# Two attention layers, a mixing layer and a feed-forward block

A Trainium2 kernel in Tile, and a series of changes to it. Each change is traced through the code, then its result is given.

The kernel keeps 512 tokens as sixteen channel blocks of `[128, 512]` and splits float32 operands of its projections into a high and a low float32r part, so that `mm3` forms a product from three matmuls. Weights stream through `wpool`, which has three slots each for `wraw`, `wh` and `wl`, while PSUM is shared out as banks by tag in every phase. Statistics, attention and recurrent work are written as Python generators: `later` queues them, and `tick`, called twice in each `proj_chunk`, traces one step of each between projection matmuls. Vector and Scalar evacuate banks and, with GpSimd, do the elementwise work, and DMAs start from the Sync queue. Order comes from dependences recorded as instructions are traced, from slot releases, and from a few `issue_after` edges.

## The inputs

The reference program's inputs, by name, type and shape:

~~~text
x: float32 [1, 512, 2048]
norm_g: float32 [2, 2048]
w_in: float32 [2, 2048, 2048]
w_out: float32 [2, 512, 2048]
diff_lam: float32 [1, 4, 32]
diff_subln_g: float32 [1, 64]
final_norm_g: float32 [2048]
pre_mix_norm_2: float32 [1, 2048]
w_in_2: float32 [1, 2048, 5640]
gdn_conv_w_2: float32 [1, 4, 1536]
gdn_a_log_2: float32 [1, 4]
gdn_dt_bias_2: float32 [1, 4]
gdn_norm_w_2: float32 [1, 128]
lru_conv_w_2: float32 [1, 4, 512]
lru_conv_b_2: float32 [1, 512]
lru_wa_2: float32 [1, 8, 64, 64]
lru_ba_2: float32 [1, 8, 64]
lru_wx_2: float32 [1, 8, 64, 64]
lru_bx_2: float32 [1, 8, 64]
lru_lambda_2: float32 [1, 512]
sgu_ln_w_2: float32 [1, 512]
sgu_ln_b_2: float32 [1, 512]
sgu_ws_2: float32 [1, 4, 128, 128]
sgu_b_2: float32 [1, 4, 128]
sconv_w_2: float32 [1, 3, 512]
grp_norm_w_2: float32 [1, 3, 512]
w_out_2: float32 [1, 2048, 2048]
post_mix_norm_2: float32 [1, 2048]
pre_ffn_norm_2: float32 [1, 2048]
ffn_up_2: float32 [1, 2048, 11264]
ffn_conv_w_2: float32 [1, 3, 11264]
ffn_conv_b_2: float32 [1, 11264]
ffn_down_2: float32 [1, 5632, 2048]
post_ffn_norm_2: float32 [1, 2048]
~~~

## The kernel

This version passes the check below. Parts that the changes do not touch are left out, as marked.

~~~python
import math
from contextlib import ExitStack
import concourse.bass as bass
import concourse.tile as tile
from concourse import mybir
F32 = mybir.dt.float32
F32R = mybir.dt.float32r
AF = mybir.ActivationFunctionType
OP = mybir.AluOpType
AX = mybir.AxisListType
PSUM = bass.MemoryType.PSUM
DRAM = bass.MemoryType.DRAM
S = 512
D = 2048
KB = 16
EPS = 1e-6
NEG = -1e30
FF = 5632
NH = FF // 128
GRP = 4
LAMBDA_INIT = 0.8 - 0.6 * math.exp(-0.3 * 1)
PV = {}
# ... lines 23 to 31 left out
NPV = _n
NPV0 = PV["fconv"][0]
CS = {}
# ... lines 35 to 41 left out
NCS = _n
NCS0 = CS["ntri"][0]
def build(tc, a, out, stop=None, dbg=None):
    nc = tc.nc
    V, T, A, G, SP = nc.vector, nc.tensor, nc.scalar, nc.gpsimd, nc.sync
    ctx = ExitStack()
    def tpool(**kw):
        return tc.tile_pool(reuse_waits="tile", **kw) if kw.get("space") != DRAM else tc.tile_pool(**kw)
    consts = ctx.enter_context(tpool(name="consts", bufs=1))
    xpool = ctx.enter_context(tpool(name="xpool", bufs=1))
    wpool = ctx.enter_context(tpool(name="wpool", bufs=3))
    SM = [None]
    def sm(shape, name, bufs=4):
        return SM[0].tile(shape, F32, name=name, bufs=bufs)
    def phase_small(stack, name):
        SM[0] = stack.enter_context(tpool(name=name, bufs=4))
    dram = ctx.enter_context(tpool(name="dram", bufs=1, space=DRAM))
    pv = consts.tile([128, NPV0], F32, name="pv")
    cs = consts.tile([128, NCS0], F32, name="cs")
    SP.dma_start(pv, a["pv"][:, :NPV0])
    def vec(name, i=0, n=1):
        o = PV[name][0] + i
        return pv[:, o:o + n]
    def cst(name):
        o, w = CS[name]
        return cs[:, o:o + w]
    ones = consts.tile([128, 2], F32, name="ones")
    V.memset(ones, 1.0)
    mhalf = consts.tile([128, 16], F32, name="mhalf")
    V.memset(mhalf, -0.5)
    rb = consts.tile([128, S], F32, name="rb")
    accA = consts.tile([128, S], F32, name="accA")
    accB = consts.tile([128, S], F32, name="accB")
    XH = [xpool.tile([128, S], F32R, name=f"xh{k}") for k in range(KB)]
    XL = [xpool.tile([128, S], F32R, name=f"xl{k}") for k in range(KB)]
    x2d = dram.tile([KB, 128, S], F32, name="x2d")
    x3d = dram.tile([KB, 128, S], F32, name="x3d")
    def split(h, l, src, scale=None):
        if scale is None:
            A.activation(h, src, AF.Copy)
            V.tensor_tensor(l, src, h, op=OP.subtract)
        else:
            A.activation(h, src, AF.Copy, scale=scale)
            V.scalar_tensor_tensor(l, src, scale, h, op0=OP.mult, op1=OP.subtract)
    def wload(src, n=1024):
        raw = wpool.tile([128, 1024], F32, name="wraw")
        SP.dma_start(raw[:, :n], src)
        wh = wpool.tile([128, 1024], F32R, name="wh")
        wl = wpool.tile([128, 1024], F32R, name="wl")
        split(wh[:, :n], wl[:, :n], raw[:, :n])
        return wh, wl
    def mm3(ps, lh, ll, rh, rl, start, stop):
        T.matmul(ps, lh, rh, start=start, stop=False)
        T.matmul(ps, lh, rl, start=False, stop=False)
        T.matmul(ps, ll, rh, start=False, stop=stop)
    fill = []
    def later(g):
        fill.append(g)
    def tick():
        for g in list(fill):
            if next(g, fill) is fill:
                fill.remove(g)
    def drain():
        while fill:
            tick()
    def finish(g):
        for _ in g:
            pass
        if g in fill:
            fill.remove(g)
    def proj_chunk(ps, wd, m, c, hook=None, w=None):
        wh, wl = w or wload(wd[m, :, c * 1024:(c + 1) * 1024])
        for i in range(8):
            k = 8 * c + i
            s = slice(i * 128, (i + 1) * 128)
            mm3(ps, wh[:, s], wl[:, s], XH[k], XL[k], k == 0, k == KB - 1)
            if hook:
                hook(k)
            if i % 4 == 3:
                tick()
    def proj(pp, wd, m, hook=None):
        ps = pp("pj")
        for c in range(2):
            proj_chunk(ps, wd, m, c, hook)
        return ps
    def banks(stack, name, tags):
        pool = stack.enter_context(tpool(name=name, bufs=1, space=PSUM))
        def alloc(tag):
            return pool.tile([128, S], F32, name=f"{name}_{tag}", tag=tag, bufs=tags[tag])
        return alloc
    def accumulate(acc, sq, first):
        if first:
            return sq
        V.tensor_tensor(acc, acc, sq, op=OP.add)
        return acc
    def tok_sum(ps, sq, w=4, first=True, last=True):
        for j in range(w):
            T.matmul(ps[:, j:j + 1], sq[:, j * 128:(j + 1) * 128], ones[:, 0:1],
                     start=(first and j == 0), stop=last, skip_group_check=True)
    def rsq(r, ps, mean, w=4):
        v = sm([128, 16], "rsv")
        V.tensor_scalar(v[:, :w], ps, mean, EPS, op0=OP.mult, op1=OP.add)
        G.tensor_tensor(r, v[:, :w], mhalf[:, :w], op=OP.pow)
    def bcast(ps, r, w=4):
        for j in range(w):
            T.transpose(ps[:, j * 128:(j + 1) * 128], r[:, j:j + 1].to_broadcast([128, 128]), cst("ident"))
    def rms_tok(pp, tag, sq, n):
        ps = pp(tag)
        tok_sum(ps, sq)
        r = sm([128, 4], "rtok")
        rsq(r, ps[:, :4], 1.0 / n)
        return r
    def rms_row(pp, tag, sq, n, dst):
        r = rms_tok(pp, tag, sq, n)
        yield
        yield
        ps = pp(tag)
        bcast(ps, r)
        A.activation(dst, ps, AF.Copy)
    def to_tok(pp, tag, src, dst):
        yield
        ps = pp(tag)
        for j in range(4):
            T.transpose(ps[:, j * 128:(j + 1) * 128], src[:, j * 128:(j + 1) * 128], cst("ident"))
        A.activation(dst, ps, AF.Copy)
    HALF = [(i + 16) % 32 for i in range(32)]
    res = ExitStack()
    rp_ = res.enter_context(tpool(name="res", bufs=1))
    XR = [rp_.tile([128, S], F32, name=f"xr{k}") for k in range(KB)]
    def attn_layer(layer):
        P = ExitStack()
        phase_small(P, f"l{layer}s")
        p1 = P.enter_context(tpool(name=f"l{layer}a", bufs=1))
        nsc = 2 if layer == 0 else 3
        pp = banks(P, f"l{layer}p", {"pj": 3, "sc": nsc, "tr": 4 - nsc, "po": 1})
        wd = a["w_in"][layer]
        def tmp(w=S):
            return p1.tile([128, S], F32, name="t", tag="t", bufs=10 if layer == 0 else 8)[:, :w]
        cosr = p1.tile([128, S], F32, name="cosr")
        sinr = p1.tile([128, S], F32, name="sinr")
        tab = p1.tile([128, S], F32, name="tab")
        yT = [p1.tile([128, S], F32, name=f"yT{k}") for k in range(4)]
        def tables():
            SP.dma_start(cosr, a["cos"][layer])
            SP.dma_start(sinr, a["sin"][layer])
            SP.dma_start(tab, a["tab"][layer])
        if layer == 0:
            ps0 = [pp("pj") for m in range(3)]
            w0 = []
            for m in range(3):
                w0.append([wpool.tile([128, 1024], F32 if n == "wraw" else F32R, name=n) for n in ("wraw", "wh", "wl")])
            for piece in (slice(0, 256), slice(256, 1024)):
                for m in range(3):
                    SP.dma_start(w0[m][0][:, piece], wd[m, :, piece])
                    if piece.start == 0 and m < 2:
                        SP.dma_start(XR[m], a["xT"][m])
                for m in range(3):
                    split(w0[m][1][:, piece], w0[m][2][:, piece], w0[m][0][:, piece])
                if piece.start == 0:
                    split(XH[0], XL[0], XR[0], vec("norm_g0", 0))
            w1 = []
            for k in range(2, KB):
                SP.dma_start(XR[k], a["xT"][k])
                if k in (8, 12):
                    m = (k - 8) // 4
                    raw = wpool.tile([128, 1024], F32, name="wraw")
                    SP.dma_start(raw, wd[m, :, 1024:2048])
                    w1.append((raw, [[p1.tile([128, S], F32R, name=f"qk{m}{c}{n}") for n in "hl"] for c in range(2)]))
            for k in range(KB):
                if k > 0:
                    split(XH[k], XL[k], XR[k], vec("norm_g0", k))
                if k in (9, 13):
                    raw, hl = w1[(k - 9) // 4]
                    for c in range(2):
                        split(*hl[c], raw[:, c * S:(c + 1) * S])
                if k < 8:
                    for m in range(3):
                        c = slice(k * 128, (k + 1) * 128)
                        mm3(ps0[m], w0[m][1][:, c], w0[m][2][:, c], XH[k], XL[k], k == 0, False)
            wh, wl = wload(wd[2, :, 1024:2048])
            SP.dma_start(cs, a["cs"][:, :NCS0])
            tables()
            tab2 = p1.tile([128, S], F32, name="tab2")
            SP.dma_start(tab2, a["tab"][1])
            for k in range(KB):
                sq = accA if k == 0 else tmp()
                A.activation(sq, XR[k], AF.Square)
                accumulate(accA, sq, k == 0)
            stat = rms_row(pp, "po", accA, D, rb)
            for m in range(3):
                for k in range(8, KB):
                    if m < 2:
                        h, l = w1[m][1][(k - 8) // 4]
                        c = slice((k % 4) * 128, (k % 4 + 1) * 128)
                    else:
                        h, l = wh, wl
                        c = slice((k - 8) * 128, (k - 7) * 128)
                    mm3(ps0[m], h[:, c], l[:, c], XH[k], XL[k], False, k == KB - 1)
                    if (m, k) in ((1, 11), (2, 8)):
                        next(stat)
                    elif (m, k) == (2, 10):
                        finish(stat)
            ready = {m: ps0[m] for m in range(3)}
        else:
            R = {}
            for n in ("ident", "ntri", "nones", "nmask"):
                R[n] = p1.tile([128, 128], F32R, name=n + "R")
                raw = tmp(128)
                SP.dma_start(raw, a["cs"][:, CS[n][0]:CS[n][0] + 128])
                V.tensor_copy(R[n], raw)
            identR, ntriR, nonesR, nmaskR = R["ident"], R["ntri"], R["nones"], R["nmask"]
            tables()
            stat = rms_row(pp, "po", accA, D, rb)
            later(stat)
            ready = {0: proj(pp, wd, 0)}
        finish(stat)
        V.tensor_tensor(cosr, cosr, rb, op=OP.mult)
        V.tensor_tensor(sinr, sinr, rb, op=OP.mult)
        if layer == 1:
            lf = tmp(128).rearrange("p (a b) -> p a b", a=4)
            SP.dma_start(lf, bass.AP(tensor=a["diff_lam"].tensor, offset=a["diff_lam"].offset,
# ... lines 263 to 269 left out
            nlam = p1.tile([128, 1], F32, name="nlam")
            V.tensor_scalar(nlam, le[:, 1:2], le[:, 0:1], LAMBDA_INIT, op0=OP.subtract, op1=OP.subtract)
            gscale = p1.tile([128, 1], F32, name="gscale")
            V.tensor_scalar(gscale, vec("subln"), 1.0 - LAMBDA_INIT, None, op0=OP.mult)
        def rope_evac(ps, h, l):
            sh = tmp()
            V.stream_shuffle(sh, ps, HALF)
            t1 = tmp()
            V.tensor_tensor(t1, ps, cosr, op=OP.mult)
            V.tensor_tensor(sh, sh, sinr, op=OP.mult)
            V.tensor_tensor(t1, t1, sh, op=OP.add)
            split(h, l, t1)
        def plain_evac(ps, h, l, scale):
            t1 = tmp()
            V.scalar_tensor_tensor(t1, ps, scale, rb, op0=OP.mult, op1=OP.mult)
            split(h, l, t1)
        def qkv(pair):
            b = pair % 2
            out_ = []
            for part in range(3):
                m = 3 * pair + part
                ps = ready.get(m) or proj(pp, wd, m)
                if part == 2:
                    t1 = tmp()
                    V.tensor_tensor(t1, ps, rb, op=OP.mult)
                    v = p1.tile([128, S], F32, name=f"v{b}")
                    later(to_tok(pp, "tr", t1, v))
                    out_.append(v)
                    continue
                h = p1.tile([128, S], F32R, name=f"qk{part}{b}h")
                l = p1.tile([128, S], F32R, name=f"qk{part}{b}l")
# ... lines 301 to 306 left out
        def scores(q, k, rows, qb):
            W = (qb + 1) * 128
            qs = slice(qb * 128, W)
            scs = [pp("sc") for r in rows]
            for n, (i, j) in enumerate(((0, 0), (0, 1), (1, 0))):
                for sc, r in zip(scs, rows):
                    T.matmul(sc[:, :W], q[i][r, qs], k[j][r, :W], start=(n == 0), stop=(n == 2))
            return scs
        def softmax_exp(sc, qb, scale, den, tb):
            W = (qb + 1) * 128
            e = tmp()
            mx = sm([128, 1], "mx")
            V.tensor_tensor_reduce(e[:, :W], sc[:, :W], tb[:, S - W:], 1.0, -3e38, OP.add, OP.max, mx)
            nm = sm([128, 1], "nm")
            V.tensor_scalar(nm, mx, -scale, None, op0=OP.mult)
            A.activation(e[:, :W], e[:, :W], AF.Exp, bias=nm, scale=scale, accum_out=den)
            return e
        def transposed(e, qb):
            W = (qb + 1) * 128
            tr = pp("tr")
            for j in range(qb + 1):
                T.transpose(tr[:, j * 128:(j + 1) * 128], e[:, j * 128:(j + 1) * 128], cst("ident"))
            pt = tmp()
            A.activation(pt[:, :W], tr[:, :W], AF.Copy)
            return pt
        def pv_mm(po, pt, v, hh, qb):
            for j in range(qb + 1):
                T.matmul(po[:, qb * 128 + hh * 64:qb * 128 + hh * 64 + 64], pt[:, j * 128:(j + 1) * 128],
                         v[:, j * 128 + hh * 64:j * 128 + hh * 64 + 64], start=(j == 0), stop=(j == qb))
        def y_scale(qb, po, r):
            yt = p1.tile([128, 128], F32, name="yt", bufs=4)
            V.tensor_tensor(yt.rearrange("p (h d) -> p h d", h=2),
                            po[:, qb * 128:(qb + 1) * 128].rearrange("p (h d) -> p h d", h=2),
                            r[:, :, None].to_broadcast([128, 2, 64]), op=OP.mult)
            return yt
        def y_channels(pair, qb, yt):
            tr = pp("tr")
            T.transpose(tr[:, :128], yt, cst("ident"))
            A.activation(yT[pair][:, qb * 128:(qb + 1) * 128], tr[:, :128], AF.Copy)
        def softmax_attention(pair, q, k, v, tb):
            po = pp("po")
            U = [{} for qb in range(4)]
            def s0(qb):
                U[qb]["den"] = sm([128, 2], "den")
                scs = scores(q, k, [slice(0, 64), slice(64, 128)], qb)
                U[qb]["e"] = [softmax_exp(scs[hh], qb, 0.125, U[qb]["den"][:, hh:hh + 1], tb) for hh in range(2)]
            def s1(qb):
                U[qb]["pt"] = [transposed(e, qb) for e in U[qb]["e"]]
            def s2(qb):
                for hh in range(2):
                    pv_mm(po, U[qb]["pt"][hh], v, hh, qb)
                rd = sm([128, 2], "rd")
                V.reciprocal(rd, U[qb]["den"])
                U[qb]["yt"] = y_scale(qb, po, rd)
            def s3(qb):
                y_channels(pair, qb, U[qb]["yt"])
            for step in ([(s0, 0)], [], [(s1, 0), (s0, 1)], [(s2, 0)], [(s3, 0), (s1, 1), (s0, 2)], [(s2, 1)],
                         [(s3, 1), (s1, 2), (s0, 3)], [(s2, 2)], [(s3, 2), (s1, 3)], [(s2, 3)], [(s3, 3)]):
                for f, qb in step:
                    f(qb)
                yield
        def diff_attention(pair, q, k, v):
            scale = 1.0 / math.sqrt(32.0)
            po = pp("po")
            E, PT, R, YT = {}, {}, {}, {}
            def s0(u):
                qb, hh = divmod(u, 2)
                W = (qb + 1) * 128
                den = sm([128, 2], "den")
                scs = scores(q, k, [slice(hh * 64 + i * 32, hh * 64 + i * 32 + 32) for i in range(2)], qb)
                es = [softmax_exp(scs[i], qb, scale, den[:, i:i + 1], tab) for i in range(2)]
                rd = sm([128, 2], "rd")
                V.reciprocal(rd, den)
# ... lines 380 to 384 left out
            def s1(u):
                PT[u] = transposed(E[u], u // 2)
            def s2(u):
                qb, hh = divmod(u, 2)
                pv_mm(po, PT[u], v, hh, qb)
                if hh:
                    ss = sm([128, 2], "oss")
                    for i in range(2):
                        sq = tmp(64)
                        A.activation(sq, po[:, qb * 128 + i * 64:qb * 128 + i * 64 + 64], AF.Square,
                                     accum_out=ss[:, i:i + 1])
                    R[qb] = sm([128, 2], "or")
                    rsq(R[qb], ss, 1.0 / 64, w=2)
            def s3(u):
                if u % 2:
                    YT[u // 2] = y_scale(u // 2, po, R[u // 2])
            def s4(u):
                if u % 2:
                    y_channels(pair, u // 2, YT[u // 2])
            stages = (s0, s1, s2, s3, s4)
            for step in range(8 + len(stages) - 1):
                for n in reversed(range(len(stages))):
                    if 0 <= step - n < 8:
                        stages[n](step - n)
                yield
        def stick_breaking(pair, q, k, v):
            po = pp("po")
            def logits(hh):
                r = slice(hh * 64, hh * 64 + 64)
                zA, zB, zC = pp("sc"), pp("sc"), pp("sc")
# ... lines 415 to 422 left out
                for s in (3, 2, 1, 0):
                    W = S - 128 * s
                    e = tmp(W)
                    A.activation(e, z[s], AF.Abs)
                    A.activation(e, e, AF.Exp, scale=-1.0)
                    u = tmp(W)
                    V.tensor_scalar(u, e, 1.0, None, op0=OP.add)
                    V.scalar_tensor_tensor(e, u, -1.0, e, op0=OP.add, op1=OP.subtract)
                    A.activation(u, u, AF.Ln)
                    V.tensor_tensor(u, u, e, op=OP.subtract)
                    V.scalar_tensor_tensor(u, z[s], 0.0, u, op0=OP.max, op1=OP.add)
                    if s == 0:
                        ph, pl = tmpr(W), tmpr(W)
                    else:
                        ph = p1.tile([128, W], F32R, name=f"sph{s}")
                        pl = p1.tile([128, W], F32R, name=f"spl{s}")
                    split(ph, pl, u)
                    sp[s] = (ph, pl)
                return z, sp
            def weights(s, z, sp):
                for j in range(3, s, -1):
                    o = 128 * (j - s)
                    for part in sp[j]:
                        T.matmul(z[s][:, o:], nonesR, part, start=False, stop=False, skip_group_check=True)
                T.matmul(z[s], ntriR, sp[s][0], start=False, stop=False, skip_group_check=True)
                T.matmul(z[s], ntriR, sp[s][1], start=False, stop=True, skip_group_check=True)
                e = p1.tile([128, S - 128 * s], F32, name=f"at{s}")
                A.activation(e, z[s], AF.Exp)
                return e
            def values(hh, at):
                for qb in range(4):
                    o = po[:, qb * 128 + hh * 64:qb * 128 + hh * 64 + 64]
                    for s in range(qb + 1):
                        T.matmul(o, at[s][:, (qb - s) * 128:(qb - s + 1) * 128],
                                 v[:, s * 128 + hh * 64:s * 128 + hh * 64 + 64], start=(s == 0), stop=(s == qb))
# ... lines 458 to 471 left out
            for qb in range(4):
                yt = p1.tile([128, 128], F32, name="yt", bufs=4)
# ... lines 474 to 478 left out
        def tmpr(w):
            return p1.tile([128, S], F32R, name="tr_", tag="t", bufs=10 if layer == 0 else 8)[:, :w]
# ... lines 481 to 488 left out
        YH, YL = [], []
        for b in range(4):
# ... lines 491 to 508 left out
            for lst, hl in ((YH, "h"), (YL, "l")):
                lst.append(p1.tile([128, S], F32R, name=f"y{b}{hl}", tag=f"qk{b % 2}{b // 2}{hl}"))
# ... lines 511 to 513 left out
        if layer == 1:
            gg = p1.tile([128, 16], F32, name="gg")
            V.tensor_tensor(gg, vec("final_g", 0, 16), vec("pre_mix", 0, 16), op=OP.mult)
        wo = {}
        def out_mm(ps, m, ks):
            if m // 2 not in wo:
                wo[m // 2] = wload(a["w_out"][layer][m // 2])
            wh, wl = wo[m // 2]
            for k in ks:
                s = slice((m % 2 * 4 + k) * 128, (m % 2 * 4 + k + 1) * 128)
                mm3(ps, wh[:, s], wl[:, s], YH[k], YL[k], k == 0, k == 3)
# ... lines 525 to 527 left out
        for mp in range(8):
            for mi in range(2):
# ... lines 530 to 533 left out
                else:
                    ps = pp("pj")
                    out_mm(ps, m, range(4))
                V.tensor_tensor(XR[m], ps, XR[m], op=OP.add)
# ... lines 538 to 541 left out
                sc = vec("norm_g1", m) if layer == 0 else gg[:, m:m + 1]
                split(XH[m], XL[m], XR[m], sc)
                sq = accA if m == 0 else tmp()
                A.activation(sq, XR[m], AF.Square)
                accumulate(accA, sq, m == 0)
        if layer == 1:
            early = [wload(a["w_in2"][c // 2, :, c % 2 * 1024:c % 2 * 1024 + 1024]) for c in range(3)]
            for m in range(KB):
                sq = accB if m == 0 else tmp()
                A.activation(sq, XR[m], AF.Square, scale=vec("final_g", m))
                accumulate(accB, sq, m == 0)
        P.close()
        return last if layer == 0 else early
    last = attn_layer(0)
    if stop in ("x1", "y1"):
        res.close()
        ctx.close()
        return
    with tc.issue_after(last.ins):
        pre = A.preload_act_table_set("natural_log_exp_and_others")
    with tc.issue_after(pre.ins):
        early = attn_layer(1)
    res.close()
    if stop in ("x2", "y2"):
        ctx.close()
        return
    rc = consts.tile([128, 4], F32, name="rc")
    rf = consts.tile([128, 4], F32, name="rf")
    P = ExitStack()
    phase_small(P, "m1s")
    p1 = P.enter_context(tpool(name="m1", bufs=1))
    pt = P.enter_context(tpool(name="mt", bufs=1))
    pp = banks(P, "mp", {"pj": 3, "gp": 4, "op": 1})
    def gps():
        return pp("gp")
    wd = a["w_in2"]
    def norms():
        st = gps()
        tok_sum(st, accA)
        rsq(rf, st[:, :4], 1.0 / D)
        yield
        st = gps()
        tok_sum(st, accB)
        rf2 = sm([128, 4], "rf2")
        V.tensor_tensor(rf2, rf, rf, op=OP.mult)
        V.tensor_tensor(rf2, rf2, st[:, :4], op=OP.mult)
        r2 = sm([128, 4], "r2")
        rsq(r2, rf2, 1.0 / D)
        V.tensor_tensor(rc, rf, r2, op=OP.mult)
        yield
        bc = gps()
        bcast(bc, rc)
        A.activation(rb, bc, AF.Copy)
    def tmp(tag="t", bufs=5, w=S):
        return pt.tile([128, w], F32, name=tag, tag=tag, bufs=bufs)
    stat = norms()
    ready = {}
    for n in range(4):
        if n % 2 == 0:
            ready[n // 2] = ps = pp("pj")
        if n == 2:
            later(stat)
        proj_chunk(ps, wd, n // 2, n % 2, w=early[n] if n < 3 else None)
    finish(stat)
    braw = p1.tile([128, 16, 8], F32, name="braw")
    SP.dma_start(braw, a["w_ba"])
    bhl = p1.tile([128, 16, 16], F32R, name="bhl")
    split(bhl[:, :, 0:8], bhl[:, :, 8:16], braw)
    bta = p1.tile([128, 4, 8], F32, name="bta")
    ps = gps()
    for k in range(KB):
        T.matmul(ps[:16, :], bhl[:, k, :], XH[k], start=(k == 0), stop=False, skip_group_check=True)
        T.matmul(ps[:8, :], bhl[:, k, 0:8], XL[k], start=False, stop=(k == KB - 1), skip_group_check=True)
    bac = p1.tile([16, S], F32, name="bac", tag="vb_")
    A.activation(bac, ps[:16, :], AF.Copy)
    def softplus(dst, y, shape):
        e = sm(shape, "spe" + str(shape[1:]))
        A.activation(e, y, AF.Abs)
        A.activation(e, e, AF.Exp, scale=-1.0)
        d = sm(shape, "spd" + str(shape[1:]))
        V.tensor_scalar(d, e, 2.0, None, op0=OP.add)
        V.reciprocal(d, d)
        V.tensor_tensor(e, e, d, op=OP.mult)
        V.tensor_tensor(d, e, e, op=OP.mult)
        q = sm(shape, "spq" + str(shape[1:]))
        V.tensor_scalar(q, d, 2.0 / 19, 2.0 / 17, op0=OP.mult, op1=OP.add)
        for c in (15, 13, 11, 9, 7, 5, 3, 1):
            V.tensor_tensor(q, q, d, op=OP.mult)
            V.tensor_scalar(q, q, 2.0 / c, None, op0=OP.add)
        V.tensor_tensor(q, q, e, op=OP.mult)
        V.scalar_tensor_tensor(dst, y, 0.0, q, op0=OP.max, op1=OP.add)
    alog = p1.tile([128, 8], F32, name="alog")
    SP.dma_start(alog, bass.AP(tensor=a["ad"].tensor, offset=a["ad"].offset, ap=[[0, 128], [1, 8]]))
    beta = p1.tile([128, 4, 4], F32, name="beta")
    gg_ = p1.tile([128, 4, 4], F32, name="ggd")
    gc = p1.tile([128, 16], F32, name="gc")
    ekg = p1.tile([128, 16], F32, name="ekg")
    ckb = p1.tile([128, 16], F32, name="ckb")
    gl = p1.tile([128, 2, 16], F32, name="gl")
    def gates():
# ... lines 642 to 645 left out
        p16 = ps[:, :64].rearrange("p (a b) -> p a b", a=4)
        A.activation(bta, p16[:, :, 8:16], AF.Copy)
        V.tensor_tensor(bta, p16[:, :, 0:8], bta, op=OP.add)
        V.tensor_tensor(bta, bta, rc[:, :, None].to_broadcast([128, 4, 8]), op=OP.mult)
        A.activation(beta, bta[:, :, 0:4], AF.Exp, scale=-1.0)
        V.tensor_scalar(beta, beta, 1.0, None, op0=OP.add)
        V.reciprocal(beta, beta)
        ya = sm([128, 4, 4], "ya")
        V.tensor_tensor(ya, bta[:, :, 4:8], alog[:, None, 4:8].to_broadcast([128, 4, 4]), op=OP.add)
        softplus(gg_, ya, [128, 4, 4])
        ea = sm([128, 4], "ea")
        A.activation(ea, alog[:, 0:4], AF.Exp)
        V.tensor_scalar(ea, ea, -1.0, None, op0=OP.mult)
        V.tensor_tensor(gg_, gg_, ea[:, None, :].to_broadcast([128, 4, 4]), op=OP.mult)
        gf = gg_.rearrange("p a b -> p (a b)")
        yield
        yield
        ps = gps()
        T.matmul(ps[:, 0:16], cst("tri64"), gf, start=True, stop=True)
        T.matmul(ps[:, 16:32], cst("blk64"), gf, start=True, stop=True)
        T.matmul(ps[:, 32:48], cst("blk64")[:, 0:1].to_broadcast([128, 128]), gf, start=True, stop=True)
        T.matmul(ps[:, 48:64], cst("blk64")[:, 64:65].to_broadcast([128, 128]), gf, start=True, stop=True)
        V.tensor_copy(gc, ps[:, 0:16])
        V.tensor_tensor(ekg, ps[:, 16:32], gc, op=OP.subtract)
        A.activation(ekg, ekg, AF.Exp)
        A.activation(gl.rearrange("p a b -> p (a b)"), ps[:, 32:64], AF.Exp)
        A.activation(ckb, gc, AF.Exp)
        V.tensor_tensor(ckb, ckb, beta.rearrange("p a b -> p (a b)"), op=OP.mult)
    later(gates())
    clam = p1.tile([128, 4], F32, name="clam")
    nl = sm([128, 4], "nl")
    V.tensor_scalar(nl, vec("llam", 0, 4), -1.0, None, op0=OP.mult)
    softplus(clam, nl, [128, 4])
    nclam = p1.tile([128, 4], F32, name="nclam")
    V.tensor_scalar(nclam, clam, 8.0, None, op0=OP.mult)
    V.tensor_scalar(clam, clam, -8.0, None, op0=OP.mult)
    def pad_tile(npad):
        p = pt.tile([128, S + 4], F32, name="pad", bufs=2)
        V.memset(p[:, 0:npad], 0.0)
        return p
    def conv(dst, p, n, wv, bias=None):
        if bias is None:
            A.activation(dst, p[:, n - 1:n - 1 + S], AF.Copy, scale=wv(n - 1))
        else:
            A.activation(dst, p[:, n - 1:n - 1 + S], AF.Identity, scale=wv(n - 1), bias=bias)
        for i in range(n - 2, -1, -1):
            V.scalar_tensor_tensor(dst, p[:, i:i + S], wv(i), dst, op0=OP.mult, op1=OP.add)
    qT = p1.tile([128, 4, S], F32, name="qT")
    kT = p1.tile([128, 4, S], F32, name="kT")
    vT = p1.tile([128, 4, S], F32, name="vT")
    for h in range(4):
        for part, dst in ((0, qT), (1, kT), (2, vT)):
            blk = part * 4 + h
            ps = ready.pop(3 * h + part, None) or proj(pp, wd, 3 * h + part)
            p = pad_tile(3)
            V.tensor_tensor(p[:, 3:3 + S], ps, rb, op=OP.mult)
# ... lines 702 to 704 left out
    def v3(t):
        return t.rearrange("p (h d) -> p h d", h=4)
    def gt(i):
        return pt.tile([128, S], F32, name=f"g{i}", tag=f"g{i}")
    bf = beta.rearrange("p a b -> p (a b)")
    ro = p1.tile([128, 16], F32, name="ro")
    HS = [slice(h * 128, (h + 1) * 128) for h in range(4)]
    def mm4(lhs, rhs):
        ps = gps()
        for h in range(4):
            T.matmul(ps[:, HS[h]], lhs(h), rhs(h), start=True, stop=True)
        return ps
    def tr4(src):
        ps = gps()
        for h in range(4):
            T.transpose(ps[:, HS[h]], src(h), cst("ident"))
        return ps
    def bc4(name):
        return cst(name)[:, None, :].to_broadcast([128, 4, 128])
    ssq = p1.tile([128, 16], F32, name="ssq")
    sso = p1.tile([128, 16], F32, name="sso")
    def squares(src, dst):
        junk = tmp()
        for h in range(4):
            A.activation(junk[:, HS[h]], src[:, HS[h]], AF.Square, accum_out=dst[:, h:h + 1])
    def delta_rule():
        Sst = None
        yield
        for blk in range(4):
# ... lines 734 to 762 left out
            Q = gt(0)
# ... lines 764 to 777 left out
            QK = mm4(lambda h: kT[:, h, bs], lambda h: qT[:, h, bs])
            V.tensor_tensor(at, QK, at, op=OP.mult)
            KK = mm4(lambda h: kT[:, h, bs], lambda h: kb[:, HS[h]])
# ... lines 781 to 804 left out
            for c in range(2):
# ... lines 806 to 820 left out
                Sn = pt.tile([128, S], F32, name="Sst", bufs=2)
# ... lines 822 to 839 left out
    yb = [p1.tile([128, S], F32, name=f"yb{i}") for i in range(4)]
# ... lines 841 to 880 left out
    for i in range(4):
        lwa = pt.tile([128, 2, 128], F32, name="lwa", bufs=1)
# ... lines 883 to 893 left out
    vk = [p1.tile([128, S], F32, name=f"vk{j}") for j in range(4)]
    yc = [p1.tile([128, S], F32, name=f"yc{i}") for i in range(4)]
    sgv = p1.tile([128, 8], F32, name="sgv")
    SP.dma_start(sgv, a["pv"][:, PV["sgu_w"][0]:PV["sgu_w"][0] + 8])
    bmix = p1.tile([128, 4, 128], F32, name="bmix")
    SP.dma_start(bmix, bass.AP(tensor=a["sgu_bs"].tensor, offset=a["sgu_bs"].offset, ap=[[0, 128], [128, 4], [1, 128]]))
    wsT = p1.tile([128, 4, 128], F32, name="wsT")
    SP.dma_start(wsT, a["sgu_ws"])
    V.tensor_tensor(wsT, wsT, cst("tril")[:, None, :].to_broadcast([128, 4, 128]), op=OP.mult)
    def sgu_bias():
        yield
        ps = gps()
        T.matmul(ps, ones[:, 0:1].to_broadcast([128, 128]), wsT.rearrange("p a b -> p (a b)"), start=True, stop=True)
        for i in range(4):
            V.scalar_tensor_tensor(bmix[:, i, :], ps[:, HS[i]], sgv[:, 4 + i:5 + i], bmix[:, i, :], op0=OP.mult, op1=OP.add)
    later(sgu_bias())
    def sgu_rows(i, g):
# ... lines 911 to 918 left out
        for j in range(4):
# ... lines 920 to 924 left out
            rsq(rs, mv[:, 1:2], 1.0, w=1)
            V.tensor_scalar(vk[j], vk[j], mv[:, 0:1], rs, op0=OP.subtract, op1=OP.mult)
    def sgu_mix(i, u):
        yield
        yield
        vm = gps()
        for j in range(4):
            T.matmul(vm[:, HS[j]], vk[j][:, HS[i]], wsT[:, i, :], start=True, stop=True)
        V.scalar_tensor_tensor(v3(yc[i]), v3(vm), sgv[:, i:i + 1], bmix[:, None, i, :].to_broadcast([128, 4, 128]),
                               op0=OP.mult, op1=OP.add)
        V.tensor_tensor(yc[i], yc[i], u, op=OP.mult)
        if i == 3:
            yield from group_norm(yc, 1)
    for part in range(2):
        for i in range(4):
            ps = proj(pp, wd, 28 - 4 * part + i)
            g = tmp("u", 2)
            V.tensor_tensor(g, ps, rb, op=OP.mult)
            A.activation(g, g, AF.Gelu_apprx_tanh)
            later((sgu_mix if part else sgu_rows)(i, g))
    ydt = p1.tile([128, 4, S], F32, name="ydt", tag="qT")
    yd = [ydt[:, i, :] for i in range(4)]
    for i in range(4):
        ps = proj(pp, wd, 36 + i)
        cg = tmp("u", 2)
        V.tensor_tensor(cg, ps, rb, op=OP.mult)
        ps = proj(pp, wd, 40 + i)
        p = pad_tile(2)
        V.tensor_tensor(p[:, 2:2 + S], ps, rb, op=OP.mult)
# ... lines 954 to 956 left out
        V.tensor_tensor(cv, cv, rb, op=OP.mult)
        ps = proj(pp, wd, 32 + i)
        V.tensor_tensor(yd[i], ps, cv, op=OP.mult)
    later(group_norm(yd, 2))
    ys = yb + yc + yd + [vT[:, h, :] for h in range(4)]
    def take(k):
        if k < 12 and stop != "ymix":
            split(XH[k], XL[k], ys[k])
    for h in range(4):
        if h == 3:
            drain()
        ps = proj(pp, wd, 12 + h, take if h == 3 else None)
        zz = tmp()
        V.tensor_tensor(zz, ps, rb, op=OP.mult)
        A.activation(zz, zz, AF.Silu)
        bc = gps()
        bcast(bc, ro.rearrange("p (b h) -> p h b", h=4)[:, h])
        V.scalar_tensor_tensor(vT[:, h, :], vT[:, h, :], vec("gnorm"), bc, op0=OP.mult, op1=OP.mult)
        V.tensor_tensor(vT[:, h, :], vT[:, h, :], zz, op=OP.mult)
    if stop == "ymix":
        for k in range(KB):
            SP.dma_start(dbg[k], ys[(k + 12) % 16])
        P.close()
        ctx.close()
        return
    for k in range(12, KB):
        split(XH[k], XL[k], ys[k])
    P.close()
    P = ExitStack()
    phase_small(P, "o1s")
    p1 = P.enter_context(tpool(name="o1", bufs=1))
    pp = banks(P, "op", {"pj": 6, "st": 2})
    P2 = ExitStack()
    p2 = P2.enter_context(tpool(name="o2", bufs=1))
    def tmp(w=S):
        return p1.tile([128, S], F32, name="t", bufs=2)[:, :w]
    pvf = p1.tile([128, 352], F32, name="pvf")
    SP.dma_start(pvf, a["pv"][:, NPV0:NPV0 + 352])
    def fvec(name, i):
        o = PV[name][0] - NPV0 + i
        return pvf[:, o:o + 1]
    ym = [p1.tile([128, S], F32, name=f"ym{m}") for m in range(KB)]
    x2 = [p2.tile([128, S], F32, name=f"x2{m}") for m in range(KB)]
    rfb = pp("st")
    bcast(rfb, rf)
    for m in range(KB):
        SP.dma_start(x2[m], x2d[m])
        V.scalar_tensor_tensor(x2[m], x2[m], vec("final_g", m), rfb, op0=OP.mult, op1=OP.mult)
    wd = a["ffn_up"]
    w0 = [[None], [None], [None]]
    st = pp("st")
    for m in range(KB):
        if m in (12, 13):
            raw = wpool.tile([128, 1024], F32, name="wraw")
            SP.dma_start(raw, wd[m - 12, :, 1024:2048])
            w0[m - 12].append([p2.tile([128, 1024], F32R, name=f"wx{m}{n}") for n in "hl"])
            split(*w0[m - 12][1], raw)
        ps = pp("pj")
        proj_chunk(ps, a["w_out2"], m, 0)
        if m == KB - 1:
            w0[0][0] = wload(wd[0, :, 0:1024])
            tok_sum(st, accA, last=False)
        proj_chunk(ps, a["w_out2"], m, 1)
        sq = accA if m == 0 else tmp()
        A.activation(sq, ps, AF.Square)
        if m < KB - 1:
            accumulate(accA, sq, m == 0)
        A.activation(ym[m], ps, AF.Copy, scale=vec("post_mix", m))
    tok_sum(st, sq, first=False)
    for m in (1, 2):
        w0[m][0] = wload(wd[m, :, 0:1024])
    ps0 = [pp("pj") for m in range(3)]
    r = sm([128, 4], "rtok")
    rsq(r, st[:, :4], 1.0 / D)
    rpb = pp("st")
    bcast(rpb, r)
    for k in range(KB):
        V.tensor_tensor(ym[k], ym[k], rpb, op=OP.mult)
        V.tensor_tensor(x2[k], ym[k], x2[k], op=OP.add)
        SP.dma_start(x3d[k], x2[k])
        if stop == "x3":
            SP.dma_start(dbg[k], x2[k])
        split(XH[k], XL[k], x2[k], vec("pre_ffn", k))
        if k == 8:
            w0[2].append(wload(wd[2, :, 1024:2048]))
        for m in range(3):
            wh, wl = w0[m][k // 8]
            c = slice((k % 8) * 128, (k % 8 + 1) * 128)
            mm3(ps0[m], wh[:, c], wl[:, c], XH[k], XL[k], k == 0, k == KB - 1)
    def pre_ffn():
        for k in range(KB):
            sq = accA if k == 0 else tmp()
            A.activation(sq, x2[k], AF.Square)
            accumulate(accA, sq, k == 0)
            if k % 3 == 2:
                yield
        yield
        yield from rms_row(pp, "st", accA, D, rb)
    stat = pre_ffn()
    later(stat)
    ready = {m: ps0[m] for m in range(3)}
    for m in range(3, 6):
        ready[m] = proj(pp, wd, m)
    finish(stat)
    P2.close()
    if stop == "x3":
        P.close()
        ctx.close()
        return
    pt = P.enter_context(tpool(name="ft", bufs=2))
    yo = [p1.tile([128, S], F32, name=f"yo{m}", tag=f"ym{m}") for m in range(KB)]
    def ffn_up(g):
        H = []
        for jj in range(GRP):
            j = g * GRP + jj
            cc = []
            for part in range(2):
                blk = part * NH + j
                ps = ready.get(2 * j + part) or proj(pp, wd, 2 * j + part)
                p = pt.tile([128, S + 4], F32, name="pad")
                V.memset(p[:, 0:2], 0.0)
                V.tensor_tensor(p[:, 2:2 + S], ps, rb, op=OP.mult)
                c = pt.tile([128, S], F32, name=f"cv{part}")
                A.activation(c, p[:, 2:2 + S], AF.Identity, scale=fvec("fconv", 2 * 88 + blk), bias=fvec("fconvb", blk))
                for i in (1, 0):
                    V.scalar_tensor_tensor(c, p[:, i:i + S], fvec("fconv", i * 88 + blk), c, op0=OP.mult, op1=OP.add)
# ... lines 1083 to 1085 left out
            hh = pt.tile([128, S], F32R, name=f"hh{jj}")
            hl = pt.tile([128, S], F32R, name=f"hl{jj}")
# ... lines 1088 to 1103 left out
    NG = NH // GRP
    H = [None] * NG
# ... lines 1106 to 1110 left out
    for mp in range(8):
        raw = wpool.tile([128, 1024], F32, name="wraw")
# ... lines 1113 to 1116 left out
    def products(half, hook):
# ... lines 1118 to 1134 left out
        tok_sum(sts[half], sq, w=2, first=False)
    def finals(half, x3):
        hs = slice(half * 256, half * 256 + 256)
        r = sm([128, 2], "rfin")
        rsq(r, sts[half][:, :2], 1.0 / D, w=2)
        yield
        bc = pp("st")
        bcast(bc, r, w=2)
        for m in range(KB):
            V.tensor_tensor(yo[m][:, hs], yo[m][:, hs], bc[:, :256], op=OP.mult)
            (G if m % 2 or m in (2, 8) else V).tensor_tensor(yo[m][:, hs], yo[m][:, hs], x3(m), op=OP.add)
            SP.dma_start(out[m][:, hs], yo[m][:, hs])
            yield
    def x3_first(m):
        t = pt.tile([128, 256], F32, name="x3", bufs=8)
        SP.dma_start(t, x3d[m][:, 0:256])
        return t
    x3_last = []
    for i in range(8):
        t = pt.tile([128, 2, 256], F32, name="x3b", tag=f"h{'hl'[i % 2]}{i // 2}")
# ... lines 1155 to 1166 left out
def layout(inp):
# ... lines 1168 to 1170 left out
    def cols(v, n=None):
        return np.ascontiguousarray(v.reshape(-1, 128).T)
    def mblocks(w):
        k, n = w.shape
        return np.ascontiguousarray(w.reshape(k // 128, 128, n // 128, 128).transpose(2, 1, 0, 3)).reshape(n // 128, 128, k)
    def mpairs(w):
        k, n = w.shape
        t = w.reshape(k // 128, 128, n // 256, 2, 128).transpose(2, 1, 3, 0, 4)
        return np.ascontiguousarray(t).reshape(n // 256, 128, 2 * k)
    A = {}
# ... lines 1181 to 1218 left out
    def put(name, v):
        o, w = PV[name]
        assert v.shape == (128, w), (name, v.shape)
        pv[:, o:o + w] = v
# ... lines 1223 to 1248 left out
    def putc(name, v):
        o, w = CS[name]
        cs[:, o:o + w] = v
# ... lines 1252 to 1277 left out
def kernel(**inputs):
# ... lines 1279 to 1283 left out
    aps = {k[3:]: nc.dram_tensor(k, v.shape, mybir.dt.from_np(v.dtype), kind="ExternalInput").ap()
           for k, v in arrays.items()}
    out = nc.dram_tensor("out_0_dram", (KB, 128, S), F32, kind="ExternalOutput").ap()
# ... lines 1287 to 1292 left out
~~~

## The check

Each version is built for the chip and then run in the instruction-level simulator with its race detector on. The run must end, and the outputs must be finite and agree with the reference within bounds. A version can fail by a data race (a PSUM bank conflict among them), a semaphore race, a deadlock, NaN or inf, wrong values, a read of memory that it has not written, or a refusal by the build. The simulator fills memory that was never written with NaN and refuses most reads of bytes that still belong to an earlier tile. Tile gives a tile its slot at its first write; tiles of one tag take their slots in the order in which the code first writes them, while other ready work may be reordered; a deadlock over slots is found when the kernel is built.

## Change 1, to the kernel above

~~~diff
--- before.py
+++ after.py
@@ -237,9 +237,9 @@
                         h, l = wh, wl
                         c = slice((k - 8) * 128, (k - 7) * 128)
                     mm3(ps0[m], h[:, c], l[:, c], XH[k], XL[k], False, k == KB - 1)
-                    if (m, k) in ((1, 11), (2, 8)):
+                    if (m, k) == (1, 12):
                         next(stat)
-                    elif (m, k) == (2, 10):
+                    elif (m, k) == (2, 12):
                         finish(stat)
             ready = {m: ps0[m] for m in range(3)}
         else:
~~~

The change regroups the layer 0 steps of the `rms_row` generator `stat`: one `next(stat)` after product (1, 12) replaces two, and `finish(stat)` moves from (2, 10) to (2, 12). Two things are to be checked: whether `rb` is written before `cosr` and `sinr` are multiplied by it, and whether the single `po` bank is released by `rsq` before `bcast` first writes it again.

`rms_row` runs `rms_tok` up to its first `yield`, passes a second bare `yield`, and then traces `ps = pp(tag)`, `bcast(ps, r)` and `A.activation(dst, ps, AF.Copy)`, with `rb` as `dst`. The loop takes `k` from 8 to 15 for each `m`, so (1, 12) and (2, 12) occur once each, in that order. `next(stat)` stops at the first `yield`, and `finish(stat)` exhausts the generator and writes `rb`. The second `finish(stat)`, ahead of `V.tensor_tensor(cosr, cosr, rb, op=OP.mult)`, finds nothing left. Both multiplies are traced after the write of `rb` and depend on it.

The tag `po` has one bank. Its first tile is filled by the four matmuls of `tok_sum` and read by the `V.tensor_scalar` in `rsq`, all at (1, 12); the rest of `rsq` uses only `v`, `mhalf` and `r`. The second tile is first written by `bcast` at (2, 12), eight products later. `bcast` needs `r`, which is computed from `v`, so it already stands behind the read that frees the bank, and the wait closes no circle.

Verdict: it passes the check.

Result: the version passed the check.

## Change 2, to the kernel above

~~~diff
--- before.py
+++ after.py
@@ -589,6 +589,7 @@
         rsq(r2, rf2, 1.0 / D)
         V.tensor_tensor(rc, rf, r2, op=OP.mult)
         yield
+        yield
         bc = gps()
         bcast(bc, rc)
         A.activation(rb, bc, AF.Copy)
@@ -602,7 +603,6 @@
         if n == 2:
             later(stat)
         proj_chunk(ps, wd, n // 2, n % 2, w=early[n] if n < 3 else None)
-    finish(stat)
     braw = p1.tile([128, 16, 8], F32, name="braw")
     SP.dma_start(braw, a["w_ba"])
     bhl = p1.tile([128, 16, 16], F32R, name="bhl")
~~~

The change adds a third `yield` to `norms`, before its `bcast`, and removes the `finish(stat)` call after the four `proj_chunk` calls. Two things are to be checked: whether the ticks after `later(stat)` carry `norms` through its write of `rb` before any reader of `rb` is traced, and whether the `gp` banks taken by `norms` are released for the `bhl` product and `gates`.

`proj_chunk` calls `tick()` where `i % 4 == 3`, twice in its eight rounds. `later(stat)` stands ahead of the chunk of `n == 2`, so chunks 2 and 3 supply four ticks. Tick 1 computes `rf`. Tick 2 computes `rc` and stops at the first of the two adjacent yields. Tick 3 reaches the second. Tick 4 traces `bcast(bc, rc)` and `A.activation(rb, bc, AF.Copy)`, and `tick` removes the generator. The multiply `V.tensor_tensor(p[:, 3:3 + S], ps, rb, op=OP.mult)` and `later(gates())` both stand further down, so `rb` and `rc` are written before their readers are traced.

`gp` has four banks, of which `norms` takes three. The first is read by `rsq(rf, st[:, :4], 1.0 / D)`, the second by `V.tensor_tensor(rf2, rf2, st[:, :4], op=OP.mult)`, the third by the copy into `rb`. Each read is traced in the step that fills the bank, so no bank is held across a `yield`. The `bhl` product takes the fourth, read out by `A.activation(bac, ps[:16, :], AF.Copy)`, and `gates` finds banks whose readers are already traced.

Verdict: it passes the check.

Result: the version passed the check.

## Change 3, to the kernel above

This one passes the check and is taken as given; a later change starts from it.

~~~diff
--- before.py
+++ after.py
@@ -79,10 +79,9 @@
     def split(h, l, src, scale=None):
         if scale is None:
             A.activation(h, src, AF.Copy)
-            V.tensor_tensor(l, src, h, op=OP.subtract)
-        else:
-            A.activation(h, src, AF.Copy, scale=scale)
-            V.scalar_tensor_tensor(l, src, scale, h, op0=OP.mult, op1=OP.subtract)
+            return V.tensor_tensor(l, src, h, op=OP.subtract)
+        A.activation(h, src, AF.Copy, scale=scale)
+        return V.scalar_tensor_tensor(l, src, scale, h, op0=OP.mult, op1=OP.subtract)
     def wload(src, n=1024):
         raw = wpool.tile([128, 1024], F32, name="wraw")
         SP.dma_start(raw[:, :n], src)
@@ -192,9 +191,9 @@
                 w0.append([wpool.tile([128, 1024], F32 if n == "wraw" else F32R, name=n) for n in ("wraw", "wh", "wl")])
             for piece in (slice(0, 256), slice(256, 1024)):
                 for m in range(3):
-                    SP.dma_start(w0[m][0][:, piece], wd[m, :, piece])
                     if piece.start == 0 and m < 2:
                         SP.dma_start(XR[m], a["xT"][m])
+                    SP.dma_start(w0[m][0][:, piece], wd[m, :, piece])
                 for m in range(3):
                     split(w0[m][1][:, piece], w0[m][2][:, piece], w0[m][0][:, piece])
                 if piece.start == 0:
~~~

## Change 4, to the kernel above

~~~diff
--- before.py
+++ after.py
@@ -660,6 +660,10 @@
         gf = gg_.rearrange("p a b -> p (a b)")
         yield
         yield
+        yield
+        yield
+        yield
+        yield
         ps = gps()
         T.matmul(ps[:, 0:16], cst("tri64"), gf, start=True, stop=True)
         T.matmul(ps[:, 16:32], cst("blk64"), gf, start=True, stop=True)
@@ -1018,7 +1022,7 @@
             tok_sum(st, accA, last=False)
         proj_chunk(ps, a["w_out2"], m, 1)
         sq = accA if m == 0 else tmp()
-        A.activation(sq, ps, AF.Square)
+        last = A.activation(sq, ps, AF.Square)
         if m < KB - 1:
             accumulate(accA, sq, m == 0)
         A.activation(ym[m], ps, AF.Copy, scale=vec("post_mix", m))
~~~

The change adds four `yield` statements to `gates` before its `tri64` and `blk64` products, and binds the `AF.Square` activation of the `w_out2` loop to `last`. Two things are to be checked: whether `gates` writes `gc`, `ekg`, `gl` and `ckb` before `delta_rule` traces a read of them, and whether no later code needs the value `last` held from `attn_layer(0)`.

`later(gates())` stands ahead of the loop that fills `qT`, `kT` and `vT`. That loop covers twelve blocks; `ready` holds blocks 0 and 1, so ten `proj` calls remain, each with two chunks and two ticks per chunk, which makes forty ticks. `gates` now has seven yields before `T.matmul(ps[:, 0:16], cst("tri64"), gf, start=True, stop=True)`, so eight steps cover it and thirty-two ticks are spare. `def delta_rule():` stands below the loop, so none of its reads can be traced before those ticks. `gc`, `ekg`, `gl` and `ckb` are written first. The readers of `p16` are traced before the yields, so the longer pause holds no `gp` bank either.

`last = attn_layer(0)` is read by `with tc.issue_after(last.ins):` a few lines below it, ahead of `attn_layer(1)`. The `w_out2` loop runs after both layer calls have returned and after the mixing phase, so the name is rebound behind that read. The activation itself keeps its operands, and binding its result adds no instruction and no edge.

Verdict: it passes the check.

Result: the version passed the check.

## Change 5, on top of change 3

This one passes the check and is taken as given; some later changes start from it.

~~~diff
--- before.py
+++ after.py
@@ -65,6 +65,7 @@
     def cst(name):
         o, w = CS[name]
         return cs[:, o:o + w]
+    A.preload_act_table_set("exp_and_others")
     ones = consts.tile([128, 2], F32, name="ones")
     V.memset(ones, 1.0)
     mhalf = consts.tile([128, 16], F32, name="mhalf")
@@ -236,9 +237,9 @@
                         h, l = wh, wl
                         c = slice((k - 8) * 128, (k - 7) * 128)
                     mm3(ps0[m], h[:, c], l[:, c], XH[k], XL[k], False, k == KB - 1)
-                    if (m, k) in ((1, 11), (2, 8)):
+                    if (m, k) == (1, 12):
                         next(stat)
-                    elif (m, k) == (2, 10):
+                    elif (m, k) == (2, 12):
                         finish(stat)
             ready = {m: ps0[m] for m in range(3)}
         else:
@@ -251,8 +252,12 @@
             identR, ntriR, nonesR, nmaskR = R["ident"], R["ntri"], R["nones"], R["nmask"]
             tables()
             stat = rms_row(pp, "po", accA, D, rb)
-            later(stat)
-            ready = {0: proj(pp, wd, 0)}
+            ps = pp("pj")
+            for c in range(2):
+                proj_chunk(ps, wd, 0, c)
+                if c == 0:
+                    later(stat)
+            ready = {0: ps}
         finish(stat)
         V.tensor_tensor(cosr, cosr, rb, op=OP.mult)
         V.tensor_tensor(sinr, sinr, rb, op=OP.mult)
@@ -401,10 +406,11 @@
                 if u % 2:
                     y_channels(pair, u // 2, YT[u // 2])
             stages = (s0, s1, s2, s3, s4)
-            for step in range(8 + len(stages) - 1):
+            for step in range(8 + len(stages)):
                 for n in reversed(range(len(stages))):
-                    if 0 <= step - n < 8:
-                        stages[n](step - n)
+                    u = step - n - (n > 0)
+                    if 0 <= u < 8:
+                        stages[n](u)
                 yield
         def stick_breaking(pair, q, k, v):
             po = pp("po")
@@ -579,6 +585,7 @@
         tok_sum(st, accA)
         rsq(rf, st[:, :4], 1.0 / D)
         yield
+        yield
         st = gps()
         tok_sum(st, accB)
         rf2 = sm([128, 4], "rf2")
@@ -587,6 +594,7 @@
         r2 = sm([128, 4], "r2")
         rsq(r2, rf2, 1.0 / D)
         V.tensor_tensor(rc, rf, r2, op=OP.mult)
+        yield
         yield
         bc = gps()
         bcast(bc, rc)
@@ -601,7 +609,6 @@
         if n == 2:
             later(stat)
         proj_chunk(ps, wd, n // 2, n % 2, w=early[n] if n < 3 else None)
-    finish(stat)
     braw = p1.tile([128, 16, 8], F32, name="braw")
     SP.dma_start(braw, a["w_ba"])
     bhl = p1.tile([128, 16, 16], F32R, name="bhl")
@@ -611,6 +618,8 @@
     for k in range(KB):
         T.matmul(ps[:16, :], bhl[:, k, :], XH[k], start=(k == 0), stop=False, skip_group_check=True)
         T.matmul(ps[:8, :], bhl[:, k, 0:8], XL[k], start=False, stop=(k == KB - 1), skip_group_check=True)
+        if k == 12:
+            finish(stat)
     bac = p1.tile([16, S], F32, name="bac", tag="vb_")
     A.activation(bac, ps[:16, :], AF.Copy)
     def softplus(dst, y, shape):
@@ -657,6 +666,10 @@
         V.tensor_scalar(ea, ea, -1.0, None, op0=OP.mult)
         V.tensor_tensor(gg_, gg_, ea[:, None, :].to_broadcast([128, 4, 4]), op=OP.mult)
         gf = gg_.rearrange("p a b -> p (a b)")
+        yield
+        yield
+        yield
+        yield
         yield
         yield
         ps = gps()
@@ -1017,21 +1030,28 @@
             tok_sum(st, accA, last=False)
         proj_chunk(ps, a["w_out2"], m, 1)
         sq = accA if m == 0 else tmp()
-        A.activation(sq, ps, AF.Square)
+        last = A.activation(sq, ps, AF.Square)
         if m < KB - 1:
             accumulate(accA, sq, m == 0)
         A.activation(ym[m], ps, AF.Copy, scale=vec("post_mix", m))
     tok_sum(st, sq, first=False)
     for m in (1, 2):
-        w0[m][0] = wload(wd[m, :, 0:1024])
+        raw = wpool.tile([128, 1024], F32, name="wraw")
+        SP.dma_start(raw, wd[m, :, 0:1024])
+        w0[m][0] = [wpool.tile([128, 1024], F32R, name=n) for n in ("wh", "wl")]
+        with tc.issue_after(last.ins):
+            behind = split(*w0[m][0], raw)
     ps0 = [pp("pj") for m in range(3)]
     r = sm([128, 4], "rtok")
     rsq(r, st[:, :4], 1.0 / D)
     rpb = pp("st")
     bcast(rpb, r)
     for k in range(KB):
-        V.tensor_tensor(ym[k], ym[k], rpb, op=OP.mult)
-        V.tensor_tensor(x2[k], ym[k], x2[k], op=OP.add)
+        with tc.issue_after(behind.ins):
+            V.tensor_tensor(ym[k], ym[k], rpb, op=OP.mult)
+        x3 = V.tensor_tensor(x2[k], ym[k], x2[k], op=OP.add)
+        if k < 2:
+            behind = x3
         SP.dma_start(x3d[k], x2[k])
         if stop == "x3":
             SP.dma_start(dbg[k], x2[k])
~~~

## Change 6, on top of change 5

~~~diff
--- before.py
+++ after.py
@@ -668,10 +668,6 @@
         gf = gg_.rearrange("p a b -> p (a b)")
         yield
         yield
-        yield
-        yield
-        yield
-        yield
         ps = gps()
         T.matmul(ps[:, 0:16], cst("tri64"), gf, start=True, stop=True)
         T.matmul(ps[:, 16:32], cst("blk64"), gf, start=True, stop=True)
@@ -1030,7 +1026,7 @@
             tok_sum(st, accA, last=False)
         proj_chunk(ps, a["w_out2"], m, 1)
         sq = accA if m == 0 else tmp()
-        last = A.activation(sq, ps, AF.Square)
+        A.activation(sq, ps, AF.Square)
         if m < KB - 1:
             accumulate(accA, sq, m == 0)
         A.activation(ym[m], ps, AF.Copy, scale=vec("post_mix", m))
~~~

The change removes four `yield` statements from `gates` and no longer binds the `AF.Square` activation of the `w_out2` loop to `last`, while `issue_after(last.ins)` stays. Two things are to be checked: whether `last` still names an instruction behind which the `w0` splits can be placed, and whether the operands of the `tri64` and `blk64` products are complete when `gates` resumes sooner.

`last` is assigned by `last = attn_layer(0)`, and `with tc.issue_after(last.ins):` already uses it for `pre`. With the assignment in the `w_out2` loop gone, the name still holds that value when the `w0` splits are traced. The edge now starts from an instruction of layer 0, traced before any weight of `w_out2` is loaded, so it can wait for none of the `wpool` tiles in use there. It runs forward to the splits and closes no circle. The splits still depend on the loads into `raw` and on the slots of `wh` and `wl`, and `behind` is still the Vector instruction that `split` returns.

`gf` is a view of `gg_`, whose last write is `V.tensor_tensor(gg_, gg_, ea[:, None, :].to_broadcast([128, 4, 4]), op=OP.mult)`, traced ahead of the two yields that remain. The four products read `gf` and therefore carry a dependence on that write, however many ticks lie between. Their other operands come from `cs`, loaded in layer 0. Resuming sooner moves the products in the trace but keeps them behind complete operands.

Verdict: it passes the check.

Result: the version passed the check.

## Change 7, to the kernel above

~~~diff
--- before.py
+++ after.py
@@ -970,7 +970,7 @@
         V.tensor_tensor(zz, ps, rb, op=OP.mult)
         A.activation(zz, zz, AF.Silu)
         bc = gps()
-        bcast(bc, ro.rearrange("p (b h) -> p h b", h=4)[:, h])
+        bcast(bc, ro[:, h * 4:h * 4 + 4])
         V.scalar_tensor_tensor(vT[:, h, :], vT[:, h, :], vec("gnorm"), bc, op0=OP.mult, op1=OP.mult)
         V.tensor_tensor(vT[:, h, :], vT[:, h, :], zz, op=OP.mult)
     if stop == "ymix":
~~~

The change passes `bcast` four adjacent columns of `ro`, starting at `h * 4`, in place of the four columns the rearranged view selects for `h`. Two things are to be checked: whether those columns hold the factors of head `h` for the four token blocks of `vT[:, h, :]`, and whether every column read for `h` below 3 is written before `drain()` runs.

`ro` is `[128, 16]`, and the pattern `"p (b h) -> p h b"` on the replaced line gives its layout: column 4b + h belongs to block b and head h. `squares` has the same shape, filling adjacent columns `dst[:, h:h + 1]` for the four heads. `bcast` spreads column `j` of its argument over `ps[:, j * 128:(j + 1) * 128]`, the tokens of block j, and the result multiplies `vT[:, h, :]`. Slice j for head h therefore belongs to column 4j + h, but `ro[:, h * 4:h * 4 + 4]` supplies column 4h + j, which is block h and head j. For h = 0, block 1 receives column 1 instead of column 4. Only j = h agrees, so twelve of the sixteen slices carry the factor of another head and block.

For `h` below 3 the new slices read columns 0 to 11, blocks 0 to 2. At the same points the replaced line read columns 12, 13 and 14 of block 3, and `for blk in range(4)` takes that block last. The factors are thus written and finite, and nothing stops the kernel. The misplaced factors pass through `ys` into `XH[12]` to `XH[15]`, and `w_out2` carries the wrong values on towards the output.

Verdict: it gives wrong values.

Result: the version gave wrong values.

~~~text
output 0 (1, 512, 2048): relative error 2.519e-01 (under 2e-2 is asked for); farthest at (0, 256, 1933): -1.5496296882629395 for 3.185145378112793
~~~

## Change 8, on top of change 5

~~~diff
--- before.py
+++ after.py
@@ -192,9 +192,9 @@
                 w0.append([wpool.tile([128, 1024], F32 if n == "wraw" else F32R, name=n) for n in ("wraw", "wh", "wl")])
             for piece in (slice(0, 256), slice(256, 1024)):
                 for m in range(3):
+                    SP.dma_start(w0[m][0][:, piece], wd[m, :, piece])
                     if piece.start == 0 and m < 2:
                         SP.dma_start(XR[m], a["xT"][m])
-                    SP.dma_start(w0[m][0][:, piece], wd[m, :, piece])
                 for m in range(3):
                     split(w0[m][1][:, piece], w0[m][2][:, piece], w0[m][0][:, piece])
                 if piece.start == 0:
@@ -237,9 +237,9 @@
                         h, l = wh, wl
                         c = slice((k - 8) * 128, (k - 7) * 128)
                     mm3(ps0[m], h[:, c], l[:, c], XH[k], XL[k], False, k == KB - 1)
-                    if (m, k) == (1, 12):
+                    if (m, k) in ((1, 11), (2, 8)):
                         next(stat)
-                    elif (m, k) == (2, 12):
+                    elif (m, k) == (2, 10):
                         finish(stat)
             ready = {m: ps0[m] for m in range(3)}
         else:
@@ -252,12 +252,8 @@
             identR, ntriR, nonesR, nmaskR = R["ident"], R["ntri"], R["nones"], R["nmask"]
             tables()
             stat = rms_row(pp, "po", accA, D, rb)
-            ps = pp("pj")
-            for c in range(2):
-                proj_chunk(ps, wd, 0, c)
-                if c == 0:
-                    later(stat)
-            ready = {0: ps}
+            later(stat)
+            ready = {0: proj(pp, wd, 0)}
         finish(stat)
         V.tensor_tensor(cosr, cosr, rb, op=OP.mult)
         V.tensor_tensor(sinr, sinr, rb, op=OP.mult)
~~~

The change restores the earlier order of the layer 0 `w0` and `XR` loads, the earlier `next(stat)` and `finish(stat)` points, and layer 1's `later(stat)` before the whole of `proj`. Two things are to be checked: whether both layers write `rb` before `cosr` and `sinr` are scaled, and whether `accA` is complete before layer 1's `stat` sums it at the first tick.

In layer 0 the two `next(stat)` calls at (1, 11) and (2, 8) take `rms_row` to its first and second `yield`, and `finish(stat)` at (2, 10) traces `bcast` and the copy into `rb`. In layer 1, `later(stat)` comes before `proj(pp, wd, 0)`, whose two chunks give four ticks. The generator needs three: `rms_tok`, the second `yield`, then the write of `rb`. The common `finish(stat)` below both branches would exhaust whatever was left, and only after it stand `V.tensor_tensor(cosr, cosr, rb, op=OP.mult)` and the line for `sinr`. Both multiplies read an `rb` of their own layer.

`accA` for layer 1 is built in layer 0's output loop: `for mp in range(8):` times `for mi in range(2):` gives sixteen rounds. The first writes the Square straight into `accA`, and the other fifteen add into it through `accumulate`. All sixteen are traced before `attn_layer(0)` returns. The four `tok_sum` matmuls of layer 1 are traced at the first tick, inside `attn_layer(1)`, and depend on the last addition; `accA` is next overwritten in layer 1's own output loop, later still. The sum is complete.

Verdict: it passes the check.

Result: the version passed the check.
